# A change to a kernel

A Trainium2 kernel in raw Bass. Each change is traced through the code before it is run; then its result is given, and at the end why.

## The inputs

From the reference program:

~~~python
D_MODEL = 1024
BATCH = 1
SEQ = 1024
DEPTH = 1
N_MIXERS = 4
EPS = 1e-6
LN_EPS = 1e-5
CHUNK = 128
D_FF = 4 * D_MODEL
GM_WIDTH = 2 * D_MODEL
GM_GROUPS = 8
GM_GDIM = GM_WIDTH // GM_GROUPS
S5_WIDTH = D_MODEL
S5_GROUP = 16
S5_GROUPS = S5_WIDTH // S5_GROUP
S5_STATE = 64
S5_DT_MIN = 1e-3
S5_DT_MAX = 1e-1
RET_HEADS = max(4, D_MODEL // 256)
RET_DK = D_MODEL // RET_HEADS
RET_DV = 2 * RET_DK
RET_QD = RET_HEADS * RET_DK
RET_VD = RET_HEADS * RET_DV
ROPE_BASE = 10000.0
SC_WIDTH = D_MODEL
CONV_WIDTH = 3
kernel_name = "interleaved_hybrid_gmlp_s5_retnet_shortconv"
~~~

The reference program's inputs, by name, type and shape:

~~~text
x: float32 [1, 1024, 1024]
norm1_g: float32 [1, 1024]
norm2_g: float32 [1, 1024]
mlp_w1: float32 [1, 1024, 4096]
mlp_w2: float32 [1, 4096, 1024]
final_g: float32 [1024]
a_w_in: float32 [1, 1024, 4096]
a_ln_g: float32 [1, 2048]
a_ws: float32 [1, 8, 128, 128]
a_bs: float32 [1, 8, 128]
a_w_out: float32 [1, 2048, 1024]
b_w_in: float32 [0, 1024, 1024]
b_log_dt: float32 [0, 64]
b_a_re: float32 [0, 64, 64]
b_a_im: float32 [0, 64, 64]
b_b_re: float32 [0, 64, 64, 16]
b_b_im: float32 [0, 64, 64, 16]
b_c_re: float32 [0, 64, 16, 64]
b_c_im: float32 [0, 64, 16, 64]
b_d: float32 [0, 1024]
b_w_glu: float32 [0, 1024, 2048]
c_w_in: float32 [0, 1024, 6144]
c_gn_g: float32 [0, 2048]
c_w_out: float32 [0, 2048, 1024]
d_w_in: float32 [0, 1024, 3072]
d_conv_w: float32 [0, 3, 1, 1024]
d_w_out: float32 [0, 1024, 1024]
~~~

## The kernel

This version passes the check below. Parts that the changes do not touch are left out, as marked.

~~~python
from contextlib import ExitStack
import concourse.bass as bass
from concourse import mybir
F32 = mybir.dt.float32
F32R = mybir.dt.float32r
ALU = mybir.AluOpType
ACT = mybir.ActivationFunctionType
P = 128
T = 1024
D = 1024
W = 2 * D
F = 4 * D
GROUPS = 8
NB = 512
# ... lines 15 to 18 left out
QT = NB // P
# ... lines 20 to 28 left out
STEPPED = {0: [], 4: ["a11", "a12", "s2", "a22"]}
REGIONS = ["a11", "a12", "a22", "s2", "s3", "s4", "s1"]
# ... lines 31 to 41 left out
def unit_double(d, pos, k):
    return (112 if d == 0 else 280 + 56 * (d - 1)) + 8 * pos + k
# ... lines 44 to 65 left out
def trunk(nc, x, norm1_g, norm2_g, mlp_w1, mlp_w2, final_g, a_w_in, a_ln_g, a_ws, a_bs, a_w_out, out):
# ... lines 67 to 73 left out
    with ExitStack() as ctx:
        def at(name, shape, offset, dt=F32):
            return nc.alloc_sbuf_tensor_at(name, shape, dt, offset=offset)
        def sem(name):
            return ctx.enter_context(nc.semaphore(name))
        BASE = 4224
        REGION = 16384
        HALF = 8192
# ... lines 82 to 85 left out
        small_at = v0_at + HALF
        def region(name):
            return BASE + REGION * REGIONS.index(name)
        high = {s: at(f"{s}_high", [P, QT, NB], region(s), F32R) for s in REGIONS}
        low = {s: at(f"{s}_low", [P, QT, NB], region(s) + HALF, F32R) for s in REGIONS}
        raw_a11 = at("raw_a11", [P, QT, NB], region("s3"))
        raw_a21 = at("raw_a21", [P, QT, NB], region("s3") + HALF)
        raw_s3 = at("raw_s3", [P, QT, NB], region("s3") + HALF)
        raw_a12 = at("raw_a12", [P, QT, NB], region("s4"))
        raw_s2 = at("raw_s2", [P, QT, NB], region("s4") + HALF)
        raw_s4 = at("raw_s4", [P, QT, NB], region("s4") + HALF)
        raw_s1 = at("raw_s1", [P, QT, NB], region("s1") + HALF)
        raw_a22 = at("raw_a22", [P, QT, NB], region("a22") + HALF)
        raw_of = {"a12": raw_a12, "s2": raw_s2, "s1": raw_s1, "s3": raw_s3, "s4": raw_s4, "a22": raw_a22}
        quad_a11 = at("quad_a11", [P, 4 * QT, P], region("a11"))
        quad_a21 = at("quad_a21", [P, 4 * QT, P], region("a22") + HALF)
        quad_a12 = at("quad_a12", [P, 4 * QT, P], region("s2"))
        quad_a22 = at("quad_a22", [P, 4 * QT, P], region("s2") + HALF)
        junk = at("junk", [P, 4, NB], region("s1"))
        junk_low = at("junk_low", [P, 4, NB], region("a22"))
        memory = at("left_and_right", [P, (r_at - BASE) // 2048, NB], BASE)
        def view(offset, blocks):
            first = (offset - BASE) // 2048
            return memory[:, first:first + blocks, :]
        quarter = [view(q_at + HALF * i, QT) for i in range(4)]
        pair_b11 = view(region("s2"), 2 * QT)
        pair_b12 = view(region("s3"), 2 * QT)
        pair_b22 = view(region("s4"), 2 * QT)
        pair_t2 = view(region("s1"), 2 * QT)
        left3 = view(region("a22"), QT)
        rows = at("rows", [P, MT, D], r_at)
        block_of = {"c11": rows[:, 0:4, 0:NB], "c12": rows[:, 0:4, NB:], "c21": rows[:, 4:8, 0:NB],
                    "c22": rows[:, 4:8, NB:]}
        ring_high = [at(f"ring_high{e}", [P, NB], ring_at + 4096 * e, F32R) for e in range(4)]
        ring_low = [at(f"ring_low{e}", [P, NB], ring_at + 4096 * e + 2048, F32R) for e in range(4)]
# ... lines 121 to 126 left out
        gain_rows = at("gain_rows", [JT, P], v0_at + 4096 + 4 * P)
        ws_t = at("ws_t", [P, GROUPS, P], small_at)
        final_b = at("final_b", [P, D], small_at)
        bias = at("bias", [P, GROUPS, P], small_at + 4096)
        scratch = at("scratch", [P, 2, NB], small_at + HALF)
        tiny_at = [small_at + HALF + 4096]
        def tiny(name, shape):
            size = 4
            for s in shape[1:]:
                size *= s
            t = at(name, shape, tiny_at[0])
            tiny_at[0] += (size + 31) // 32 * 32
            return t
# ... lines 140 to 145 stand in the diff
        neg_g1 = tiny("neg_g1", [P, KT])
        x_sq = tiny("x_sq", [P, 2, MT])
        x_ms = tiny("x_ms", [P, MT])
        x_rms = tiny("x_rms", [P, MT])
        x_rstd = tiny("x_rstd", [P, MT])
        ln_stats = tiny("ln_stats", [P, MT, 4, 6])
        ln_mv = tiny("ln_mv", [P, MT, 2])
        ln_ve = tiny("ln_ve", [P, MT])
        ln_std = tiny("ln_std", [P, MT])
        ln_rstd = tiny("ln_rstd", [P, MT])
        ln_shift = tiny("ln_shift", [P, MT])
        y_sq = tiny("y_sq", [P, 2, MT])
        y_ms_a = tiny("y_ms_a", [P, MT])
# ... lines 159 to 193 left out
        x_landed = {b: sem(f"x_landed_{b}") for b in ("a11_left", "a11_right", "a12", "a21", "a22")}
# ... lines 195 to 204 left out
        final_landed = sem("final_landed")
        g2_landed = sem("g2_landed")
# ... lines 207 to 213 stand in the diff
        out_stored = sem("out_stored")
        last_stored = sem("last_stored")
# ... lines 216 to 219 left out
        low_done = sem("low_done")
        combo_high = sem("combo_high")
        combo_low = sem("combo_low")
        combo_sum = sem("combo_sum")
# ... lines 224 to 268 left out
        def left_index(d, half):
            b = left_buffer(d, half)
            if b == 2:
                return (region("a22") - BASE) // 2048
            return (q_at - BASE) // 2048 + 4 * ((0 if d == 0 else 2) + b)
        def right_index(pos):
            place = {0: "s2", 1: "s2", 2: "s1", 3: "s4", 4: "s3", 5: "s2", 6: "s1"}[pos]
            return (region(place) - BASE) // 2048
# ... lines 277 to 280 left out
        def pair_of(d, pos, k):
            i = left_index(d, 2 * pos + k // 4) + k % 4
            j = right_index(pos) + k
# ... lines 284 to 289 stand in the diff
            eng.wait_ge(drained[bank], fill[what, bank] + 1)
        def y_final(eng, blk):
            for bank in set_of(slot_double(0, Y_FINAL[blk])):
                emptied(eng, ("double", 0, Y_FINAL[blk]), bank)
        def combo_count(n, s, k=3):
            if n == 0:
                return 4 if s == "a11" else 4 + COMBOS.index(s) + 1
            before = ["a11"] + COMBOS
# ... lines 298 to 304 stand in the diff
        @block.tensor
        def _(pe):
# ... lines 307 to 321 left out
            def single_unit(n, pos, k):
# ... lines 323 to 330 left out
                pe.wait_ge(low_done, unit(n, pos, k) + 1)
# ... lines 332 to 345 left out
            def double_unit(d, pos, k):
                pe.wait_ge(low_done, unit_double(d, pos, k) + 1)
                e = (k + 2) % 4
                left, right = (0, 1) if left_first(d, pos, k) else (1, 0)
# ... lines 350 to 357 left out
            def last_units():
                for m in range(4):
                    bank = set_of(slot_double(2, 6))[m]
                    c = slice(m * P, (m + 1) * P)
                    for k in range(4, 8):
                        if m == 0:
                            pe.wait_ge(low_done, unit_double(2, 6, k) + 1)
                        e = pair_entry(2, 6, k)
                        left, right = (0, 1) if left_first(2, 6, k) else (1, 0)
# ... lines 367 to 461 left out
        def _(sp):
            counts = {}
            def load(key, dst, src, signal, name):
                counts[name] = counts.get(name, 0) + 16
                landed[key] = (signal, counts[name])
                sp.dma_start(dst, src).then_inc(signal, 16)
# ... lines 468 to 476 left out
            def load_left(d, half):
# ... lines 478 to 481 left out
                dst = left3 if b == 2 else quarter[(0 if d == 0 else 2) + b]
# ... lines 483 to 486 left out
            def left_freed(d, half):
                if half >= 3:
                    old = half - 3
                    sp.wait_ge(low_done, unit_double(d, old // 2, 4 * (old % 2) + 3) + 1)
                elif d == 2:
                    old = half + 11
                    sp.wait_ge(low_done, unit_double(1, old // 2, 4 * (old % 2) + 3) + 1)
# ... lines 494 to 496 left out
                else:
                    n = 3 if d == 0 else 7
                    sp.wait_ge(low_done, unit(n, 4 + half, 3) + 1)
            def store_sum(n, s, src):
                sp.dma_start(sums_of(n, s), src).then_inc(sum_stored[s], 16)
# ... lines 502 to 509 left out
            def store_block(n, blk):
                block_ready(n, blk)
                if kind(n) == "v":
                    sp.dma_start(v_of(n, blk), block_of[blk]).then_inc(v_stored[blk], 16)
                else:
                    store_sum(n, {"c11": "a11", "c22": "a22", "c12": "a12"}[blk], block_of[blk])
            def store_s(n, i):
                s, src = [("s3", spare[:, :, :]), ("s1", block_of["c21"]), ("s2", block_of["c22"]),
# ... lines 518 to 533 left out
            def single(n):
# ... lines 535 to 541 left out
                if kind(n) == "u":
                    if prev in SUMMED:
                        sp.wait_ge(sum_stored["s3"], 16 * (SUMMED.index(prev) + 1))
# ... lines 545 to 547 left out
                if kind(n) == "u":
                    if prev in SUMMED:
                        sp.wait_ge(sum_stored["s1"], stored("s1", prev))
# ... lines 551 to 554 left out
                sp.wait_ge(low_done, unit(n, 3, 3) + 1)
# ... lines 556 to 575 left out
                if n not in (3, 7):
                    sp.wait_ge(low_done, unit(n, 4, 3) + 1)
# ... lines 578 to 580 left out
                    sp.wait_ge(low_done, unit(n, 5, 3) + 1)
# ... lines 582 to 592 left out
                if n not in (3, 7):
                    sp.wait_ge(low_done, unit(n, 6, 3) + 1)
# ... lines 595 to 604 left out
            def load_rows(d, blk):
                load(("rows", d, blk), block_of[blk],
                     {"c11": x_v[:, 0:4, 0:NB], "c12": x_v[:, 0:4, NB:], "c21": x_v[:, 4:8, 0:NB],
                      "c22": x_v[:, 4:8, NB:]}[blk] if d == 0 else y_of(blk), rows_landed[blk], f"rows_{blk}")
            def load_quads(b, blk, dst):
# ... lines 610 to 622 stand in the diff
                    load_left(d, half)
                if d < 2:
# ... lines 625 to 627 left out
                    left(2)
                    if d == 0:
                        left(4)
                    store_s(n, 0)
                    sp.wait_ge(sum_stored["a11"], last)
                    if d == 1:
                        sp.wait_ge(y_stored["c11"], 16)
                    load_rows(d, "c11")
# ... lines 636 to 639 left out
                    if d == 0:
# ... lines 641 to 644 left out
                        sp.wait_ge(low_done, unit_double(0, 1, 7) + 1)
# ... lines 646 to 670 left out
                if d > 0:
                    sp.wait_ge(low_done, unit_double(d, 1, 7) + 1)
# ... lines 673 to 676 left out
                if d == 0:
                    sp.wait_ge(t_summed, t_sum(3, 3))
                    load_weight(4, "b11")
                    sp.wait_ge(low_done, unit(3, 6, 3) + 1)
# ... lines 681 to 684 left out
                if d == 1:
                    sp.wait_ge(low_done, unit_double(1, 3, 7) + 1)
# ... lines 687 to 690 left out
                if d == 1:
                    sp.wait_ge(low_done, unit_double(1, 4, 7) + 1)
                    load_pair(2, "b12")
                if d == 0:
                    y_final(sp, "c12")
                    sp.dma_start(y_of("c12"), block_of["c12"]).then_inc(y_stored["c12"], 16)
                left(11)
                if d == 0:
                    load_quads("a11", "c12", quad_a11)
                left(12)
                if d == 1:
                    sp.wait_ge(low_done, unit_double(1, 5, 7) + 1)
# ... lines 703 to 705 left out
                left(13)
# ... lines 707 to 709 left out
                if d == 0:
                    y_final(sp, "c22")
# ... lines 712 to 724 stand in the diff
            load_x("a11_left", 0, 0, NB // 2)
            sp.dma_start(quarter[0][:, 0:1, :], weight(0, "b11")[:, 0:1, :]).then_inc(first_landed, 16)
            load_x("a11_right", 0, NB // 2, NB // 2)
            load(("b11", 0), quarter[0][:, 1:4, :], weight(0, "b11")[:, 1:4, :], quarter_landed[0], "quarter0")
            load_x("a12", 0, NB, NB)
            load_weight(0, "b12")
            load_x("a21", 4, 0, NB)
            load_x("a22", 4, NB, NB)
# ... lines 733 to 739 left out
            sp.dma_start(g2_fours[:, :, :], norm2_g.rearrange("a (h p j) -> p (a h) j", h=2, j=4)).then_inc(g2_landed, 16)
# ... lines 741 to 756 left out
        def _(act):
# ... lines 758 to 765 left out
            def split_high(n, pos, k):
# ... lines 767 to 773 left out
                if n == 4 and pos == 0 and k < 2:
                    act.wait_ge(unit_begun, done(unit_double(0, 6, 6)))
# ... lines 776 to 784 left out
            def split_pair_high(d, pos, k):
# ... lines 786 to 790 left out
                else:
                    act.wait_ge(*landed["left", d, 2 * pos + h])
# ... lines 793 to 804 left out
                elif (d, pos, k) == (2, 6, 7):
                    act.wait_ge(low_done, unit_double(2, 4, 7) + 1)
# ... lines 807 to 818 left out
            def evict_turned(blk, banks, steps=range(4)):
                dst = {"a11": raw_a11, "a12": raw_a12, "a21": raw_a21, "a22": raw_a22}[blk]
                kb = int(blk[2]) - 1
                for k in steps:
                    f = 4 * kb + k
                    filled(act, ("turn", 0, blk), banks[k])
                    if blk == "a11":
                        act.wait_ge(combo_low, k + 1)
                    nc.scalar.activation(dst[:, k, :], ps[:, banks[k], :], ACT.Copy, scale=g1[:, f:f + 1])\
                      .then_inc(drained[banks[k]], 1)
            def first_high(k):
# ... lines 830 to 866 stand in the diff
            def snap(n, i):
                pos, blk = [(0, "c11"), (2, "c12"), (3, "c22")][i]
# ... lines 869 to 872 left out
                elif n == 4:
                    act.wait_ge(y_stored[blk], 16)
                elif n > 2:
                    act.wait_ge(s_summed, s_sum(n - 1, 0))
                    act.wait_ge(sum_stored[["a11", "s4", "s2"][i]], stored(["a11", "s4", "s2"][i], n - 1))
# ... lines 878 to 889 left out
            def activate(n, blk):
                banks = chain_set(n)
                if blk == "c21":
# ... lines 893 to 897 left out
                    elif n > 4:
                        act.wait_ge(sum_stored["s1"], stored("s1", n - 1))
                if kind(n) == "v":
                    act.wait_ge(x_inverted, 1)
                    for m in range(4):
                        src = finished(n, blk, m)
# ... lines 904 to 916 left out
                for m in range(4):
                    src = finished(n, blk, m)
                    nc.scalar.activation(block_of[blk][:, m, :], src, ACT.Relu)\
                      .then_inc(drained[banks[m]] if blk == "c21" else relued, 1)
                for m in range(4):
# ... lines 922 to 925 left out
                    nc.scalar.activation(block_of[blk][:, m, :], block_of[blk][:, m, :], ACT.Square).then_inc(acted, 1)
            def normalise(n, blk):
# ... lines 928 to 931 left out
                for m in range(4):
                    c = slice(4 * tb + m, 4 * tb + m + 1)
                    nc.scalar.activation(held[:, m, :], held[:, m, :], ACT.Identity, bias=ln_shift[:, c],
                                         scale=ln_rstd[:, c]).then_inc(normed, 1)
            def square_rows(d, blk, sums, signal, steps=range(4)):
                tb, fb = int(blk[1]) - 1, int(blk[2]) - 1
                pos = Y_FINAL[blk]
                if blk == "c12":
                    act.wait_ge(sum_stored["s3"], 32 if d == 0 else 16 * len(SUMMED))
# ... lines 941 to 944 left out
            def single(n):
                if n == 0:
                    evict_turned("a12", set_of(1))
                    high_combo(0, "a12")
# ... lines 949 to 951 left out
                    evict_turned("a22", set_of(1))
# ... lines 953 to 955 left out
                    snap(0, 0)
# ... lines 957 to 962 stand in the diff
                    split_high(4, 1, 3)
                else:
# ... lines 965 to 968 left out
                    else:
                        activate(n - 1, "c21")
# ... lines 971 to 980 stand in the diff
                    snap(n, 0)
# ... lines 982 to 987 left out
                if n in (0, 4):
                    high_combo(n, "s1")
                split_high(n, 3, 1)
                if n == 0:
                    high_combo(0, "s3")
# ... lines 993 to 1044 left out
            def double(d):
                for pos in range(7):
# ... lines 1047 to 1053 left out
                    if pos == 6 and d == 2:
                        square_rows(2, "c11", o_sq, o_squared, (0, 1))
                    split_pair_high(d, pos, 5)
                    if pos == 6 and d == 2:
                        square_rows(2, "c11", o_sq, o_squared, (2, 3))
                        act.wait_ge(o_step, 2)
                        nc.scalar.activation(o_rms[:, 0:4], o_ms[:, :], ACT.Sqrt).then_inc(o_rooted, 1)
# ... lines 1061 to 1074 stand in the diff
                    for k in range(4):
                        if pos < 6 or d == 1:
                            split_pair_high(d, pos + 1, k)
                        elif d == 0:
# ... lines 1079 to 1081 left out
            def square_x(steps, first, end):
                for m in steps:
                    if (m, first) in ((0, NB), (4, 0)):
                        act.wait_ge(x_landed["a12" if m == 0 else "a21"], 16)
                    if m == 4:
                        act.wait_ge(x_landed["a22"], 16)
# ... lines 1088 to 1123 left out
            for i, m in enumerate((4, 5, 6, 7)):
                square_rows(2, "c21", o_sq, o_squared, [i])
                act.wait_ge(o_squared, 9 + m)
                nc.scalar.activation(o_rms[:, m:m + 1], o_sq[:, 0, m:m + 1], ACT.Sqrt, bias=o_ms_a[:, m:m + 1],
                                     scale=1.0 / D).then_inc(o_rooted, 1)
# ... lines 1129 to 1132 left out
        def _(dve):
# ... lines 1134 to 1154 left out
                    nc.vector.tensor_tensor(block_of["c21"][:, m, :], ps[:, bank, :], scale_b[:, 1, :], ALU.mult)\
# ... lines 1156 to 1158 left out
            def split_low(n, pos, k):
                if pos == 7:
                    n, pos = n + 1, 0
                dve.wait_ge(high_done, unit(n, pos, k) + 1)
                nc.vector.tensor_tensor(ring_low[k][:, :], right_place(n, pos)[:, k, :],
                                        ring_high[k][:, :].bitcast(F32), ALU.subtract).then_inc(low_done, 1)
            def split_pair_low(d, pos, k):
# ... lines 1166 to 1168 left out
                dve.wait_ge(high_done, unit_double(d, pos, k) + 1)
                nc.vector.tensor_tensor(pair_low[e][:, :, :], pair_of(d, pos, k), pair_high[e][:, :, :].bitcast(F32),
                                        ALU.subtract).then_inc(low_done, 1)
# ... lines 1172 to 1176 left out
            def sum_t(n, i):
                q = {b: quarter[i][:, :, :] for b, i in places(n).items()}
                if i == 0:
                    dve.wait_ge(*landed["b12", n])
                    dve.wait_ge(low_done, unit(n, 0, 3) + 1)
                    args = q["b11"], q["b12"], q["b11"]
                elif i == 1:
                    dve.wait_ge(*landed["b22", n])
                    dve.wait_ge(t_summed, t_sum(n, 0))
                    dve.wait_ge(low_done, unit(n, 1, 3) + 1)
# ... lines 1187 to 1190 left out
                else:
                    dve.wait_ge(*landed["b21 again", n])
                    dve.wait_ge(low_done, unit(n, 2, 3) + 1)
                    args = q["b21"], q["b11"], q["b21"]
                nc.vector.tensor_tensor(*args, ALU.subtract).then_inc(t_summed, 1)
            def sum_t_double(d, i, h):
                c = slice(4 * h, 4 * h + 4)
                if i == 0:
                    dve.wait_ge(*landed["b11", d, h])
                    dve.wait_ge(*landed["b12", d, h])
                    dve.wait_ge(low_done, unit_double(d, 0, 4 * h + 3) + 1)
# ... lines 1202 to 1209 left out
                else:
                    dve.wait_ge(*landed["b21", d, h])
                    dve.wait_ge(low_done, unit_double(d, 2, 4 * h + 3) + 1)
                    args = pair_t2[:, c], pair_b11[:, c], pair_t2[:, c]
                nc.vector.tensor_tensor(*args, ALU.subtract).then_inc(t_summed, 1)
            def first_low(k):
                dve.wait_ge(combo_high, k + 1)
                nc.vector.scalar_tensor_tensor(out=low["a11"][:, k, :], in0=ps[:, 4 + k, :], scalar=g1[:, k:k + 1],
                                               in1=high["a11"][:, k, :].bitcast(F32), op0=ALU.mult, op1=ALU.subtract)\
                  .then_inc(combo_low, 1)
            def low_a11(n, k):
                dve.wait_ge(combo_high, (10 if n == 4 else 0) + k + 1)
                nc.vector.tensor_tensor(low["a11"][:, k, :], raw_a11[:, k, :], high["a11"][:, k, :].bitcast(F32),
                                        ALU.subtract).then_inc(combo_low, 1)
            def low_turned(s):
                for k in range(4):
                    dve.wait_ge(combo_high, combo_count(4, s, k))
                    nc.vector.scalar_tensor_tensor(out=low[s][:, k, :], in0=raw_of[s][:, k, :],
                                                   scalar=g2_fours[:, 0, k:k + 1],
                                                   in1=high[s][:, k, :].bitcast(F32), op0=ALU.mult, op1=ALU.subtract)\
                      .then_inc(combo_low, 1)
            def low_step(n, s, k):
                dve.wait_ge(combo_high, combo_count(n, s, k))
                nc.vector.tensor_tensor(low[s][:, k, :], raw_of[s][:, k, :], high[s][:, k, :].bitcast(F32),
                                        ALU.subtract).then_inc(combo_low, 1)
            def low_combo(n, s):
# ... lines 1236 to 1248 stand in the diff
                        for bank in set_of(1):
                            emptied(dve, ("turn", 0, blk), bank)
                    args = raw_s2[:, :, :], raw_a22[:, :, :], raw_s3[:, :, :], ALU.subtract
                elif s == "s1":
                    dve.wait_ge(combo_sum, combo_sum_count(n, "s2"))
                    args = raw_s1[:, :, :], raw_s2[:, :, :], raw_a11[:, :, :], ALU.add
                else:
# ... lines 1256 to 1273 stand in the diff
                if blk in ("c12", "c22") and kind(n) == "u":
                    dve.wait_ge(p5_added, n - 1)
                for m in range(4):
# ... lines 1277 to 1279 left out
                    nc.vector.tensor_tensor(block_of[blk][:, m, :], ps[:, bank, :], block_of[blk][:, m, :], ALU.add)\
                      .then_inc(drained[bank], 1)
            ADD_TO = ["c11", "c22", "c12", "c12", "c22", "c11", "c21"]
            def add_rows(d, pos, steps=range(4)):
# ... lines 1284 to 1290 left out
                for m in steps:
# ... lines 1292 to 1296 left out
                    if d == 0:
                        nc.vector.tensor_tensor(piece, ps[:, bank, :], piece, ALU.add).then_inc(drained[bank], 1)
                    else:
                        nc.vector.scalar_tensor_tensor(
                            out=piece, in0=ps[:, bank, :], scalar=y_r2[:, 4 * tb + m:4 * tb + m + 1], in1=piece,
                            op0=ALU.mult, op1=ALU.add).then_inc(drained[bank], 1)
# ... lines 1303 to 1325 left out
            def gate_product(n, blk, m):
# ... lines 1327 to 1333 left out
                nc.vector.tensor_tensor(block_of[blk][:, m, :], scratch[:, j % 2, :], block_of[blk][:, m, :],
                                        ALU.mult).then_inc(gated, 1)
# ... lines 1336 to 1344 left out
            def sum_s(n, i):
                last = SUMMED.index(n)
                c = block_of
                if i == 0:
# ... lines 1349 to 1352 left out
                    if last:
                        dve.wait_ge(sum_stored["s3"], 16 * last)
                    args = spare[:, :, :], c["c11"], c["c21"], ALU.subtract
                elif i == 1 and n == 3:
                    dve.wait_ge(gated, block_piece(1, "c21", 3))
                    dve.wait_ge(low_done, unit_double(0, 0, 3) + 1)
# ... lines 1359 to 1361 left out
                elif i == 2 and n == 3:
                    dve.wait_ge(low_done, unit_double(0, 1, 3) + 1)
                    dve.wait_ge(s_summed, s_sum(n, 0))
                    args = left3[:, :, :], c["c22"], spare[:, :, :], ALU.subtract
                elif i == 2:
                    dve.wait_ge(sum_stored["a22"], 16 * (last + 1))
                    dve.wait_ge(s_summed, s_sum(n, 0))
                    args = c["c22"], c["c22"], spare[:, :, :], ALU.subtract
                else:
                    dve.wait_ge(sum_stored["a12"], 16 * (last + 1))
                    dve.wait_ge(s_summed, s_sum(n, 2))
                    s2 = left3[:, :, :] if n == 3 else c["c22"]
                    args = c["c12"], c["c12"], s2, ALU.subtract
                nc.vector.tensor_tensor(*args).then_inc(s_summed, 1)
            def single(n):
                prev = n - 1 if n not in (0, 4) else -1
                summed = prev in SUMMED
                if n == 0:
                    sum_t(0, 0)
                    low_combo(0, "a12")
# ... lines 1382 to 1385 left out
                    sum_combo(0, "s2")
                    split_low(0, 1, 2)
# ... lines 1388 to 1396 stand in the diff
                    split_low(n, 1, 1)
                    if kind(prev) == "u":
                        gate(prev, "c21")
                    split_low(n, 1, 2)
                    split_low(n, 1, 3)
                sum_t(n, 1)
# ... lines 1403 to 1417 stand in the diff
                    sum_combo(0, "s1")
                if summed:
                    sum_s(prev, 1)
                split_low(n, 2, 2)
                if n == 4:
                    low_step(4, "s2", 3)
                    sum_combo(4, "s1")
# ... lines 1425 to 1429 left out
                if n == 2:
# ... lines 1431 to 1435 left out
                    nc.vector.tensor_scalar(ln_ve[:, :], ln_mv[:, :, 1], LN_EPS, None, ALU.add).then_inc(ln_step, 1)
# ... lines 1437 to 1439 left out
                    nc.vector.scalar_tensor_tensor(out=ln_shift[:, :], in0=ln_mv[:, :, 0], scalar=-1.0,
                                                   in1=ln_rstd[:, :], op0=ALU.mult, op1=ALU.mult).then_inc(ln_step, 1)
# ... lines 1442 to 1445 left out
                if kind(n) == "u":
                    scale_u(n, "c11")
                split_low(n, 3, 1)
                if n == 0:
                    low_combo(0, "s3")
# ... lines 1451 to 1454 left out
                    nc.vector.tensor_tensor(x_ms[:, :], x_sq[:, 0, :], x_sq[:, 1, :], ALU.add).then_inc(x_summed, 1)
                    dve.wait_ge(x_rooted, 1)
                    nc.vector.reciprocal(x_rstd[:, :], x_rms[:, :]).then_inc(x_inverted, 1)
                if summed:
                    sum_s(prev, 3)
# ... lines 1460 to 1465 stand in the diff
                    for i in range(2):
                        bank = other_set(1)[2 + i]
# ... lines 1468 to 1540 left out
            def double(d):
# ... lines 1542 to 1579 left out
                for pos in range(1, 7):
                    if d == 1 and pos == 1:
                        dve.wait_ge(y_squared, 16)
                        nc.vector.tensor_scalar(y_ms_a[:, :], y_sq[:, 1, :], 1.0 / D, EPS, ALU.mult, ALU.add)\
                          .then_inc(y_step, 1)
                        dve.wait_ge(y_step, 1)
                        nc.vector.scalar_tensor_tensor(out=y_ms[:, :], in0=y_sq[:, 0, :], scalar=1.0 / D,
                                                       in1=y_ms_a[:, :], op0=ALU.mult, op1=ALU.add).then_inc(y_step, 1)
# ... lines 1588 to 1590 left out
                    late = d == 0 and pos < 3
                    if not late:
# ... lines 1593 to 1598 stand in the diff
                            if k in (5, 6):
                                sum_t_double(0, 1, k - 5)
                        elif k < 6 and pos in (1, 2, 4):
# ... lines 1602 to 1609 stand in the diff
                              .then_inc(o_step, 1)
                            dve.wait_ge(final_landed, 16)
                            finish_first()
# ... lines 1613 to 1620 stand in the diff
                            split_pair_low(d, pos + 1, k)
                            if (d, pos, k) == (0, 1, 1):
# ... lines 1623 to 1625 left out
                        elif d == 0:
                            split_low(3, 7, k)
            def finish_first():
                dve.wait_ge(o_squared, 12)
                dve.wait_ge(o_step, 1)
                nc.vector.scalar_tensor_tensor(out=o_ms[:, :], in0=o_sq[:, 0, 0:4], scalar=1.0 / D,
                                               in1=o_ms_a[:, 0:4], op0=ALU.mult, op1=ALU.add).then_inc(o_step, 1)
# ... lines 1633 to 1636 left out
            def finish_a(m):
                nc.vector.scalar_tensor_tensor(out=rows[:, m, 0:NB], in0=rows[:, m, 0:NB], scalar=o_rstd[:, m:m + 1],
                                               in1=final_b[:, 0:NB], op0=ALU.mult, op1=ALU.mult).then_inc(o_done, 1)
            filled(dve, "g1", 7)
            nc.vector.tensor_scalar(neg_g1[:, :], ps[:, 7, 0:KT], -1.0, None, ALU.mult).then_inc(gains_negated, 1)
# ... lines 1642 to 1670 left out
        def _(pool):
# ... lines 1672 to 1675 left out
            nc.gpsimd.memset(eps[:, :], EPS).then_inc(eps_set, 1)
            nc.gpsimd.memset(x_sq[:, 1, 4:MT], 0.0).then_inc(squares_cleared, 1)
# ... lines 1678 to 1686 stand in the diff
                nc.gpsimd.tensor_tensor(rows[:, m, NB:], rows[:, m, NB:], final_b[:, NB:], ALU.mult)\
                  .then_inc(o_multiplied, 1)
# ... lines 1689 to 1704 left out
~~~

## The check

Each version is built for the chip and then run in the instruction-level simulator with its race detector on. The run must end, and the outputs must be finite and agree with the reference within bounds. A version can fail by a data race, a semaphore race, a deadlock, NaN or inf, wrong values, a read of memory that it has not written, or a refusal by the build. The simulator fills memory that was never written with NaN and refuses most reads of bytes that still belong to an earlier tile.

## Change 1, to the kernel above

~~~diff
--- before.py
+++ after.py
@@ -140,6 +140,7 @@
         ident = tiny("ident", [P, P])
         gains = tiny("gains", [P, KT + JT])
         g2_fours = tiny("g2_fours", [P, 2, QT])
+        neg_g2 = tiny("neg_g2", [P, QT])
         g1, ln_g = gains[:, 0:KT], gains[:, KT:]
         table_load = tiny("table_load", [P, 1])
         eps = tiny("eps", [P, 1])
@@ -207,7 +208,7 @@
         quads_landed = {b: sem(f"quads_landed_{b}") for b in ("a11", "a21", "a12", "a22")}
         y_turned = sem("y_turned")
         y_scaled = sem("y_scaled")
-        s3_pooled = sem("s3_pooled")
+        g2_negated = sem("g2_negated")
         v_stored = {b: sem(f"v_stored_{b}") for b in BLOCKS}
         y_stored = {b: sem(f"y_stored_{b}") for b in BLOCKS}
         sum_stored = {s: sem(f"sum_stored_{s}") for s in REGIONS}
@@ -284,6 +285,11 @@
             i, j = min(i, j), max(i, j)
             return memory[:, i:j + 1:j - i, :]
         Y_FINAL = {"c12": 3, "c22": 4, "c11": 5, "c21": 6}
+        def move_quads(eng, b, blk, dst, quadrants):
+            for q in quadrants:
+                for r in range(4):
+                    eng.dma_start(dst[32 * q:32 * q + 32, r:4 * QT:4, :],
+                                  block_of[blk][32 * r:32 * r + 32, :, P * q:P * q + P]).then_inc(quads_landed[b], 16)
         def filled(eng, what, bank):
             eng.wait_ge(full[bank], fill[what, bank] + 1)
         def emptied(eng, what, bank):
@@ -298,7 +304,7 @@
             before = sum(4 if b in STEPPED[n] else 1 for b in before[:before.index(s)])
             return 10 + before + (k if s in STEPPED[n] else 0) + 1
         def combo_sum_count(n, s, k=3):
-            return {"s2": 1, "s1": 2, "s4": 3}[s] if n == 0 else {"s2": 3 + k + 1, "s1": 8, "s4": 8 + k + 1}[s]
+            return {"s2": 1, "s1": 2, "s4": 3}[s] if n == 0 else                 {"s3": 3 + k + 1, "s2": 7 + k + 1, "s1": 12, "s4": 12 + k + 1}[s]
         def u_scaled_count(n, blk):
             return 3 * (n - 2) + BLOCKS.index(blk) + 1
         block = ctx.enter_context(nc.Block())
@@ -610,13 +616,6 @@
                 sp.wait_ge(y_stored[blk], 16)
                 for q in range(4):
                     sp.dma_start(dst[32 * q:32 * q + 32, :, :], y_quadrant(blk, q)).then_inc(quads_landed[b], 16)
-            def move_quads(b, blk, dst):
-                y_final(sp, blk)
-                for q in range(4):
-                    for r in range(4):
-                        sp.dma_start(dst[32 * q:32 * q + 32, r:4 * QT:4, :],
-                                     block_of[blk][32 * r:32 * r + 32, :, P * q:P * q + P])\
-                          .then_inc(quads_landed[b], 16)
             def double(d):
                 def left(half):
                     left_freed(d, half)
@@ -712,13 +711,15 @@
                     sp.dma_start(y_of("c22"), block_of["c22"]).then_inc(y_stored["c22"], 16)
                     load_quads("a21", "c22", quad_a21)
                     sp.wait_ge(low_done, unit_double(0, 5, 7) + 1)
-                    move_quads("a12", "c11", quad_a12)
+                    y_final(sp, "c11")
+                    move_quads(sp, "a12", "c11", quad_a12, range(4))
                     sp.dma_start(y_of("c11"), block_of["c11"]).then_inc(y_stored["c11"], 16)
                     sp.wait_ge(low_done, unit_double(0, 6, 3) + 1)
                     load_weight(4, "b12")
                     sp.wait_ge(low_done, unit_double(0, 6, 7) + 1)
                     load_weight(4, "b22")
-                    move_quads("a22", "c21", quad_a22)
+                    y_final(sp, "c21")
+                    move_quads(sp, "a22", "c21", quad_a22, (0, 1))
                     sp.dma_start(y_of("c21"), block_of["c21"]).then_inc(y_stored["c21"], 16)
             def load_x(blk, t, f, width):
                 sp.dma_start(rows[:, t:t + 4, f:f + width], x_v[:, t:t + 4, f:f + width]).then_inc(x_landed[blk], 16)
@@ -830,37 +831,32 @@
                 filled(act, ("turn", 0, "a11"), 4 + k)
                 nc.scalar.activation(high["a11"][:, k, :], ps[:, 4 + k, :], ACT.Copy, scale=g1[:, k:k + 1])\
                   .then_inc(combo_high, 1)
-            def scale_y(blk):
-                i, raw = {"a11": (0, raw_a11), "a21": (1, raw_a21)}[blk]
+            def scale_a11():
                 act.wait_ge(g2_landed, 16)
-                act.wait_ge(y_turned, i + 1)
                 for k in range(4):
-                    nc.scalar.activation(raw[:, k, :], raw[:, k, :], ACT.Copy,
-                                         scale=g2_fours[:, 2 - int(blk[2]), k:k + 1]).then_inc(y_scaled, 1)
+                    act.wait_ge(y_turned, k + 1)
+                    nc.scalar.activation(raw_a11[:, k, :], raw_a11[:, k, :], ACT.Copy,
+                                         scale=g2_fours[:, 1, k:k + 1]).then_inc(y_scaled, 1)
             def high_a11():
                 for k in range(4):
                     act.wait_ge(y_scaled, k + 1)
                     nc.scalar.activation(high["a11"][:, k, :], raw_a11[:, k, :], ACT.Copy).then_inc(combo_high, 1)
             def high_turned(s):
-                act.wait_ge(y_turned, {"a12": 3, "a22": 4}[s])
                 if s == "a12":
                     act.wait_ge(unit_begun, done(unit_double(0, 6, 5)))
                 for k in range(4):
+                    act.wait_ge(y_turned, {"a12": 8, "a22": 12}[s] + k + 1)
                     nc.scalar.activation(high[s][:, k, :], raw_of[s][:, k, :], ACT.Copy,
                                          scale=g2_fours[:, 0, k:k + 1]).then_inc(combo_high, 1)
+            def high_step(n, s, k):
+                act.wait_ge(combo_sum, combo_sum_count(n, s, k))
+                nc.scalar.activation(high[s][:, k, :], raw_of[s][:, k, :], ACT.Copy).then_inc(combo_high, 1)
             def high_combo(n, s):
                 if s in ("a12", "a22"):
                     for bank in set_of(1):
                         emptied(act, ("turn", 0, s), bank)
-                elif s in STEPPED[n]:
-                    for k in range(4):
-                        act.wait_ge(combo_sum, combo_sum_count(n, s, k))
-                        nc.scalar.activation(high[s][:, k, :], raw_of[s][:, k, :], ACT.Copy).then_inc(combo_high, 1)
-                    return
-                elif (n, s) == (4, "s3"):
-                    act.wait_ge(s3_pooled, 1)
-                else:
-                    act.wait_ge(combo_sum, combo_sum_count(n, "s1" if s == "s3" else s))
+                else:
+                    act.wait_ge(combo_sum, combo_sum_count(n, "s1" if (n, s) == (0, "s3") else s))
                 if (n, s) == (0, "s1"):
                     act.wait_ge(x_squared, 8)
                 nc.scalar.activation(high[s][:, :, :], raw_of[s][:, :, :], ACT.Copy).then_inc(combo_high, 1)
@@ -957,6 +953,9 @@
                 elif n == 4:
                     high_turned("a12")
                     split_high(4, 1, 0)
+                    y_final(act, "c21")
+                    act.wait_ge(low_done, unit_double(0, 5, 7) + 1)
+                    move_quads(act, "a22", "c21", quad_a22, (2, 3))
                     split_high(4, 1, 1)
                     square_rows(0, "c21", y_sq, y_squared)
                     split_high(4, 1, 2)
@@ -971,10 +970,17 @@
                         split_high(n, 1, 0)
                     for k in range(1, 4):
                         split_high(n, 1, k)
-                if n in (0, 4):
-                    high_combo(n, "s2")
+                if n == 0:
+                    high_combo(0, "s2")
+                if n == 4:
+                    high_step(4, "s2", 0)
+                    high_step(4, "s2", 1)
                 split_high(n, 2, 0)
+                if n == 4:
+                    high_step(4, "s2", 2)
                 split_high(n, 2, 1)
+                if n == 4:
+                    high_step(4, "s2", 3)
                 if n == 0:
                     square_x((0, 1, 2, 3), NB, D)
                 else:
@@ -1061,14 +1067,12 @@
                     if pos == 4 and d != 1:
                         square_rows(d, "c12", y_sq if d == 0 else o_sq, y_squared if d == 0 else o_squared)
                     if pos == 5 and d == 0:
-                        scale_y("a11")
+                        scale_a11()
                     split_pair_high(d, pos, 6)
                     if pos == 5 and d == 0:
                         high_a11()
                     if pos == 5 and d != 1:
                         square_rows(d, "c22", y_sq if d == 0 else o_sq, y_squared if d == 0 else o_squared)
-                    if pos == 6 and d == 0:
-                        scale_y("a21")
                     split_pair_high(d, pos, 7)
                     if pos == 6 and d == 0:
                         square_rows(0, "c11", y_sq, y_squared)
@@ -1236,13 +1240,13 @@
                 dve.wait_ge(combo_high, combo_count(n, s))
                 nc.vector.tensor_tensor(low[s][:, :, :], raw_of[s][:, :, :], high[s][:, :, :].bitcast(F32),
                                         ALU.subtract).then_inc(combo_low, 1)
-            def turn_y(blk):
+            def turn_y(blk, steps=range(4)):
                 src, dst = {"a11": (quad_a11, raw_a11), "a21": (quad_a21, raw_a21), "a12": (quad_a12, raw_a12),
                             "a22": (quad_a22, raw_a22)}[blk]
                 dve.wait_ge(quads_landed[blk], 64 if blk in ("a11", "a21") else 256)
                 dve.wait_ge(low_done, unit_double(0, 3 if blk == "a12" else 4, 7) + 1)
-                nc.vector.transpose(dst[:, :, :].rearrange("p j t -> p (j t)"),
-                                    src[:, :, :].rearrange("p t (i j) -> p j t i", j=4)).then_inc(y_turned, 1)
+                for j in steps:
+                    nc.vector.transpose(dst[:, j, :], src[:, :, j:P:4]).then_inc(y_turned, 1)
             def sum_combo(n, s):
                 if s == "s2":
                     for blk in ("a22", "a21"):
@@ -1256,18 +1260,22 @@
                     dve.wait_ge(combo_sum, combo_sum_count(n, "s1"))
                     args = raw_s4[:, :, :], raw_a12[:, :, :], raw_s2[:, :, :], ALU.subtract
                 nc.vector.tensor_tensor(*args).then_inc(combo_sum, 1)
-            def sum_turned(s):
-                if s == "s2":
-                    dve.wait_ge(y_turned, 4)
-                    dve.wait_ge(s3_pooled, 1)
-                    out, left, right = raw_s2, raw_a22, raw_s3
-                else:
-                    dve.wait_ge(combo_sum, combo_sum_count(4, "s1"))
-                    out, left, right = raw_s4, raw_a12, raw_s2
-                for k in range(4):
-                    nc.vector.scalar_tensor_tensor(out=out[:, k, :], in0=left[:, k, :], scalar=g2_fours[:, 0, k:k + 1],
-                                                   in1=right[:, k, :], op0=ALU.mult, op1=ALU.subtract)\
-                      .then_inc(combo_sum, 1)
+            def sum_turned(s, steps=range(4)):
+                for k in steps:
+                    if s == "s3":
+                        dve.wait_ge(y_turned, 4 + k + 1)
+                        dve.wait_ge(y_scaled, k + 1)
+                        dve.wait_ge(g2_negated, 1)
+                        out, left, gain, right, op = raw_s3, raw_a21, neg_g2, raw_a11, ALU.add
+                    elif s == "s2":
+                        dve.wait_ge(y_turned, 12 + k + 1)
+                        dve.wait_ge(combo_sum, combo_sum_count(4, "s3", k))
+                        out, left, gain, right, op = raw_s2, raw_a22, g2_fours[:, 0, :], raw_s3, ALU.subtract
+                    else:
+                        dve.wait_ge(combo_sum, combo_sum_count(4, "s1"))
+                        out, left, gain, right, op = raw_s4, raw_a12, g2_fours[:, 0, :], raw_s2, ALU.subtract
+                    nc.vector.scalar_tensor_tensor(out=out[:, k, :], in0=left[:, k, :], scalar=gain[:, k:k + 1],
+                                                   in1=right[:, k, :], op0=ALU.mult, op1=op).then_inc(combo_sum, 1)
             def add_block(n, blk):
                 pos = {"c11": 1, "c22": 4, "c12": 5}[blk]
                 kept = {"c11": 0, "c22": 3, "c12": 2}[blk]
@@ -1388,9 +1396,14 @@
                     split_low(0, 1, 3)
                 elif n == 4:
                     low_turned("a12")
+                    split_low(4, 1, 0)
                     sum_t(4, 0)
-                    for k in range(4):
-                        split_low(4, 1, k)
+                    split_low(4, 1, 1)
+                    for k in range(2):
+                        turn_y("a22", [k])
+                        sum_turned("s2", [k])
+                    split_low(4, 1, 2)
+                    split_low(4, 1, 3)
                 else:
                     split_low(n, 1, 0)
                     sum_t(n, 0)
@@ -1403,15 +1416,18 @@
                 if n == 0:
                     low_combo(0, "s2")
                 if n == 4:
-                    turn_y("a22")
-                    sum_turned("s2")
                     low_step(4, "s2", 0)
                 split_low(n, 2, 0)
                 if n == 4:
+                    turn_y("a22", [2])
+                    sum_turned("s2", [2])
                     low_step(4, "s2", 1)
                 if summed:
                     sum_s(prev, 0)
                 split_low(n, 2, 1)
+                if n == 4:
+                    turn_y("a22", [3])
+                    sum_turned("s2", [3])
                 if n == 4:
                     low_step(4, "s2", 2)
                 if n == 0:
@@ -1460,6 +1476,9 @@
                 if n > 0:
                     split_low(n, 3, 2)
                 if n == 1:
+                    dve.wait_ge(g2_landed, 16)
+                    nc.vector.tensor_scalar(neg_g2[:, :], g2_fours[:, 1, :], -1.0, None, ALU.mult)\
+                      .then_inc(g2_negated, 1)
                     bank = other_set(1)[1]
                     filled(dve, "gains", bank)
                     nc.vector.tensor_copy(ln_g, ps[:, bank, 0:JT]).then_inc(drained[bank], 1)
@@ -1593,6 +1612,8 @@
                         add_rows(d, pos - 1)
                     if d == 0 and pos == 5:
                         turn_y("a11")
+                    if d == 0 and pos == 6:
+                        turn_y("a21")
                     for k in range(4, 8):
                         split_pair_low(d, pos, k)
                         if d == 0 and pos == 1:
@@ -1602,8 +1623,8 @@
                             sum_t_double(d, {1: 1, 2: 2, 4: 3}[pos], k - 4)
                         if d == 0 and pos == 6:
                             low_a11(4, k - 4)
-                        if d == 0 and pos == 6 and k == 5:
-                            turn_y("a21")
+                        if d == 0 and pos == 6 and k in (5, 6):
+                            sum_turned("s3", [2 * k - 10, 2 * k - 9])
                         if d == 2 and pos == 6 and k == 5:
                             dve.wait_ge(o_squared, 8)
                             nc.vector.tensor_scalar(o_ms_a[:, :], o_sq[:, 1, :], 1.0 / D, EPS, ALU.mult, ALU.add)\
@@ -1613,8 +1634,10 @@
                     if late:
                         add_rows(d, pos - 1)
                     if pos == 6 and d == 0:
-                        turn_y("a12")
+                        turn_y("a12", [0, 1, 2])
                     for k in range(4):
+                        if pos == 6 and d == 0 and k == 1:
+                            turn_y("a12", [3])
                         if pos == 6 and d == 0 and k == 2:
                             add_rows(0, 6)
                         if pos < 6 or d == 1:
@@ -1678,9 +1701,6 @@
             pool.wait_ge(ws_landed, 16)
             nc.gpsimd.affine_select(out=ws_nat[:, :, :], in_=ws_nat[:, :, :], compare_op=ALU.is_ge, fill=0.0, base=0,
                                     pattern=[[0, GROUPS], [-1, P]], channel_multiplier=1).then_inc(ws_masked, 1)
-            pool.wait_ge(y_scaled, 8)
-            nc.gpsimd.tensor_tensor(raw_s3[:, :, :], raw_a11[:, :, :], raw_a21[:, :, :], ALU.subtract)\
-              .then_inc(s3_pooled, 1)
             pool.wait_ge(final_landed, 16)
             for m in range(MT):
                 pool.wait_ge(o_squared, m + 1)
~~~

### Trace

1. Hunks in order.
 - `neg_g2`: a new 16-byte tiny, padded to 32 bytes, which shifts the later tinies.
 - `s3_pooled` is replaced by `g2_negated`.
 - `move_quads` becomes shared and takes an engine and quadrants.
 - `combo_sum_count` is renumbered for n=4.
 - SP issues a12 in full and a22 quadrants 0 and 1; ACT issues a22 quadrants 2 and 3.
 - ACT: `scale_a11`, `high_turned` by step, new `high_step`, and a simpler `high_combo`; the s2 highs are interleaved with `split_high(4,2,k)`; `scale_y("a21")` is gone.
 - DVE: `turn_y` by column group j; `sum_turned` gains s3 and steps; a22 turns, s2 sums and s2 lows are interleaved; `neg_g2` is computed in n==1; the a21 turn moves ahead and a12 is split 3+1.
 - Pool: the s3 subtract is removed.

2. `combo_sum` at n=4. n=0 leaves 3. s3 gives 4..7 (`3 + k + 1`), s2 gives 8..11, s1 gives 12, s4 gives 13..16. DVE issues s3 as [0,1] at k=5 and [2,3] at k=6 (`2 * k - 10`, `2 * k - 9`), then s2 0, 1, 2, 3, then s1. The counts agree.

3. `y_turned`. a11 gives 1..4, a21 5..8, a12 9..12 (0, 1, 2, then 3), a22 13..16. The waits are `k + 1` in `scale_a11`, `4 + k + 1` for s3, `8 + k + 1` for a12 and `12 + k + 1` for a22 and s2. Each names the right step.

4. Is s3 the same quantity? Formerly both a11 and a21 were scaled by `g2_fours[:, 1]` (blk[2] is 1 for each) and subtracted. Now a21 · (−g) + scaled a11 is formed, and the wait on `y_scaled, k + 1` covers the scaled a11. `neg_g2` is written under `g2_negated` after `g2_landed` 16, and s3 waits on `g2_negated, 1`. Input and output share `raw_a21`/`raw_s3` bytes at identical addresses, element for element. The algebra holds.

5. `high_combo(4, "s3")` lost its pool wait. It now waits for `combo_sum` 7, which is the last s3 step. It writes high s3 over raw_a11, whose last summing reader is s1. Its n=4 call site is left out, so its position after `high_combo(4, "s1")` cannot be confirmed here.

6. `quads_landed["a22"]` is fed from two queues. SP sends 2·4 = 8 DMAs and ACT sends 8, so 16·16 = 256, and the only wait is for 256. No partial mixture can meet that value. ACT waits `y_final(act, "c21")` and `low_done` for (0,5,7) before writing region s2, which is what pair_b11 needs. This closes.

7. Can it deadlock? ACT's a22 moves need DVE's `add_rows(0, 6)`, placed before `split_low(3, 7, 2)`, and they precede `split_high(4,1,1)`. DVE's `split_low(4,1,0)` needs only `split_high(4,1,0)`, which is ahead of them. ACT high_step 0 and 1 need sums made before `split_low(4,1,2)`. High_step 2 needs the sum after `split_low(4,2,0)`, which needs only `split_high(4,2,0)`. High_step 3 needs the sum after `split_low(4,2,1)`, and ACT has issued that high. No cycle appears in the printed lines.

8. Transpose form. `src[:, :, j:P:4]` is [128,16,32], with 32 columns for j=3 as well (3, 7, ..., 127), and the destination `dst[:, j, :]` holds 512 elements. Old column `(i j)` with j=4 is 4i+j, so the data is the same. The important fact is that one step reads all 16 t rows, so it spans the whole 8192 bytes of the quad buffer.

9. Are quad bytes still intact when the later a22 steps read them? `quad_a22` is at `region("s2") + HALF`. `low["s2"]` is at `region(s) + HALF` with s = s2. These are the same 8192 bytes. `low[s][:, k, :]` is 512·4 = 2048 bytes at 2048k, which is exactly quad rows t = 4k..4k+3 with all 128 columns.

10. The DVE order at n=4, by hand:
 - turn a22 [0], sum s2 [0], turn [1], sum [1], `split_low(4,1,2)`, `split_low(4,1,3)`, `sum_t(4,1)`;
 - `low_step(4, "s2", 0)` writes bytes 0..2047, so quad t 0..3 are overwritten;
 - `split_low(4,2,0)`;
 - `turn_y("a22", [2])` reads quad t 0..15 at columns 2, 6, ..., 126, including the overwritten t 0..3;
 - sum s2 [2], then `low_step(4, "s2", 1)` overwrites t 4..7;
 - `split_low(4,2,1)`;
 - `turn_y("a22", [3])` reads t 0..7 after the overwrite.
 In the version before, the whole of `turn_y("a22")` preceded the first low step.

11. Does anything order the write and the read? `turn_y` waits only for `quads_landed` 256 and `low_done` of `unit_double(0, 4, 7)`, both old. The low step signals `combo_low`, on which no wait stands before the turn. `split_low(4,2,0)` waits for `high_done`; ACT's way there goes through high_steps 0 and 1, which wait on `combo_sum`, not `combo_low`. The printed lines show no route back to DVE from the low step's completion. The Trainium skill's VectorE page says its drain does not make a same-engine read-after-write safe, though an intervening DVE op removed the stale read in the measured case. The kernel itself uses semaphores even across intervening ops: `sum_t` i==1 waits for `t_sum(n, 0)`, and `sum_s` waits for `s_summed`. So this pair is an unordered write and read of the same SBUF bytes.

12. What if program order were accepted? Then raw_a22 step 2 has low residuals in its first 128 tokens and step 3 in its first 256. These feed s2, s1, s4 and a22, so on a chip finite wrong values would follow.

13. The same question for `quad_a12`, under high s2 at `region("s2")`: high_step 0 waits for `combo_sum` 8, which follows `y_turned` 13, past all a12 turns. That one is ordered.

14. Weighing. The overlap of `low["s2"]` with `quad_a22` is certain on every schedule, and no schedule gives right data. The race detector should meet the unordered low-step write and transpose read before the outputs are compared, so a data race is forecast, with wrong values as the next possibility.

Verdict before the run: it fails with a data race (chance of passing: 3 in 100).

### Result

The version failed with a data race.

~~~text
RaceCondition: Single-core race (core 0)
READ(quad_a22_74) without proper synchronization with prior op WRITE(s2_low_59) which is DVE instruction #463, but this READ is only synchronized with DVE instructions through #462.
Prior Instruction I-9764 : DVE TensorTensor wait:S[combo_high]>=19 out=[dt.float32r@s2_low_59_set:[[2048, 128], [1, 512]]] in=[dt.float32@raw_s2_67_set:[[2048, 128], [1, 512]], dt.float32@s2_high_52_set:[[2048, 128], [1, 512]]] op=AluOpType.subtract  update:S[combo_low]++1
Current Instruction I-9769 : DVE StreamTranspose wait:S[low_done]>=152 out=[dt.float32@raw_a22_70_set+1024:[[2048, 128], [1, 512]]] in=[dt.float32@quad_a22_74_set+2:[[2048, 128], [4, 512]]]  update:S[y_turned]++1
~~~

## Trying a fix

Steps 8 to 11 already found this. Instruction #463, I-9764, is `low_step(4, "s2", 0)`: its `s2_low_59` write waits for `combo_high` 19. I-9769 is `turn_y("a22", [2])`, reading `quad_a22_74` from element 2. A repair can finish all four a22 turns, `y_turned` 16, before that write; later sums may stay stepped.

~~~diff
--- before.py
+++ after.py
@@ -1417,8 +1417,9 @@
                     low_combo(0, "s2")
                 if n == 4:
+                    turn_y("a22", [2, 3])
+                    dve.wait_ge(y_turned, 16)
                     low_step(4, "s2", 0)
                 split_low(n, 2, 0)
                 if n == 4:
-                    turn_y("a22", [2])
                     sum_turned("s2", [2])
                     low_step(4, "s2", 1)
@@ -1427,5 +1428,4 @@
                 split_low(n, 2, 1)
                 if n == 4:
-                    turn_y("a22", [3])
                     sum_turned("s2", [3])
                 if n == 4:
~~~

The explicit wait for `y_turned` 16 puts every read of `quad_a22` before the first low write, which `combo_high` 19 alone would not, since it follows only `y_turned` 13. Turn order and all counts stay as they were, and the new wait needs only earlier DVE work. The sums and highs remain interleaved. The remaining risk is a hidden fault at the left-out s3, s1 or a22 call sites; it weighs less than the evident cure. Chance of passing: 85 in 100.

The patched version passed the check.

The run confirms that the check passes once all four a22 turns finish before the first s2 low step; the patched version was not run on a chip. The patch cures the fault. It gives up interleaving turns 2 and 3 with the s2 lows, and keeps the stepped sums, highs and lows. The move and the added wait were not tested apart, so neither is proven needed alone.

## Why change 1 failed

Bytes that two tensors share may be overwritten by one VectorE instruction only after the last read of the old contents by another has finished. Before the change one transpose read all of `quad_a22`, and the low step reached its completion through `combo_high`, `combo_sum` and `y_turned`.

A chip would likely be harmed too. The Trainium skill's PSUM page calls VectorE's queue strict FIFO, so the overwrite is issued ahead of the read. A read that sees it takes residuals for quads, and nothing guarantees the old bytes.

The trace in hindsight. The forecast of a data race was right. Steps 8 to 11 decided it, and they hold. Step 12's wrong values were never reached; the race stopped the run. The second overlap in step 10, turn 3 after low steps 0 and 1, is gone in the patched version too. Step 5 rested on a left-out call site and step 7 on printed lines only; the pass settles both doubts for the simulator.

To carry over. When a whole-buffer transform is split into steps and writes to a buffer sharing its bytes are interleaved, list which source bytes each later step still reads. A strided column slice can span the whole buffer, so each overlapping write must be ordered after the last step that still reads the bytes it overwrites.
